# A change to a kernel

A Trainium2 kernel in Tile. Each change is traced through the code before it is run; then its result is given, and at the end why.

## The inputs

From the reference program:

~~~python
D_MODEL = 1024
BATCH = 1
SEQ = 512
DEPTH = 2
GRID_W = 64
CTX_LEN = 256
A_HEADS = 4
A_HD = 64
A_WIDTH = A_HEADS * 2 * A_HD
B_HEADS = 8
B_HD = 64
B_WIDTH = B_HEADS * B_HD
B_DECAY_RANK = 64
B_ICL_RANK = 64
B_GATE_RANK = 128
C_WIDTH = 512
N_BRANCH = 3
IN_SIZES = (A_WIDTH, A_WIDTH, A_WIDTH,
            B_WIDTH, B_WIDTH, B_WIDTH,
            B_DECAY_RANK, B_ICL_RANK, B_GATE_RANK,
            C_WIDTH, C_WIDTH, C_WIDTH,
            N_BRANCH * D_MODEL)
N_IN = 3 * A_WIDTH + 3 * B_WIDTH + B_DECAY_RANK + B_ICL_RANK + B_GATE_RANK + 3 * C_WIDTH + N_BRANCH * D_MODEL
N_EXPERTS = 16
EXPERT_FF = 1024
CAPACITY_FACTOR = 2
ROPE_THETA = 10000.0
Q_BLOCK = 128
NORM_EPS = 1e-6
GN_EPS = 64e-5
kernel_name = "hybrid_diffusion_trunk"
~~~

The reference program's inputs, by name, type and shape:

~~~text
x: float32 [1, 512, 1024]
c: float32 [1, 1024]
ctx: float32 [1, 256, 1024]
c_ctx: float32 [1024]
norm1_g: float32 [2, 1024]
norm2_g: float32 [2, 1024]
ada_w: float32 [2, 1024, 6144]
ada_b: float32 [2, 6144]
w_in: float32 [2, 1024, 7936]
q_norm_g: float32 [2, 64]
k_norm_g: float32 [2, 64]
diff_lambda: float32 [2, 4, 64]
diff_subln_g: float32 [2, 128]
rwkv_conv_w: float32 [2, 3, 1536]
rwkv_w0: float32 [2, 2, 512]
rwkv_w_up: float32 [2, 2, 64, 512]
rwkv_a0: float32 [2, 2, 512]
rwkv_a_up: float32 [2, 2, 64, 512]
rwkv_g_up: float32 [2, 128, 512]
rwkv_k_k: float32 [2, 512]
rwkv_k_a: float32 [2, 512]
rwkv_r_k: float32 [2, 8, 64]
rwkv_ln_g: float32 [2, 512]
rwkv_ln_b: float32 [2, 512]
conv_w: float32 [2, 3, 512]
w_branch: float32 [2, 3, 512, 1024]
w_out: float32 [2, 1024, 1024]
router_w: float32 [2, 1024, 16]
exp_w1: float32 [2, 16, 1024, 1024]
exp_w3: float32 [2, 16, 1024, 1024]
exp_w2: float32 [2, 16, 1024, 1024]
~~~

## The kernel

This version passes the check below. Parts that the changes do not touch are left out, as marked.

~~~python
import math
from collections import deque
from contextlib import ExitStack, nullcontext
import concourse.bass as bass
import concourse.tile as tile
from concourse import mybir
from concourse.masks import make_identity
F32 = mybir.dt.float32
F32R = mybir.dt.float32r
F16 = mybir.dt.float16
BF16 = mybir.dt.bfloat16
I32 = mybir.dt.int32
AF = mybir.ActivationFunctionType
ALU = mybir.AluOpType
AX = mybir.AxisListType
PSUM = bass.MemoryType.PSUM
DRAM = bass.MemoryType.DRAM
P = 128
D = 1024
KT = 8
SEQ = 512
# ... lines 22 to 25 left out
NE = 16
CL = SEQ // 8
CC = CTX // 8
HD = 64
# ... lines 30 to 46 left out
def seg_chunks(n):
    s = int(n >= 4)
    a, b = chunks(n)
    return s, a - 4 * s, b - 4 * s, 4 + 4 * s
# ... lines 51 to 53 left out
class Trunk:
# ... lines 55 to 62 left out
    def pe(self, op, *a, **k):
        if not self.ordered:
            return op(*a, **k)
        with self.tc.issue_after(self.last) if self.last is not None else nullcontext():
# ... lines 67 to 73 left out
    def mm_group(self, out_lhsT_rhs):
        first = None
        for o, a, b in out_lhsT_rhs:
            if first is None:
# ... lines 78 to 95 left out
    def load_w(self, src, row0, nk, col0, ncol, pool=None):
# ... lines 97 to 104 left out
        self.lo_eng.tensor_tensor(lo, raw, hi.bitcast(F32), ALU.subtract)
        return hi, lo
    def unit(self, col, full, use, end=None, hp=None):
        tc, hp = self.tc, self.fill_hp if hp is None else hp
        with tc.high_priority(hp):
            hi, lo = self.load_w(self.i["w_in"][self.l], 0, KT, col, P)
        yield 0.0
        pairs = ((hi, self.hhi), (hi, self.hlo), (lo, self.hhi))
        for a, n in ((CTX, SEQ), (0, CTX))[:2 if full else 1]:
            ps = self.psmm.tile([P, 512], F32, name="pw", tag="fl", bufs=self.mm_bufs["fl"])
            for k in range(KT):
                for j, (w, h) in enumerate(pairs):
                    self.mm(ps[:, :n], w[:, k], h[:, k, a:a + n], k == 0 and j == 0, k == KT - 1 and j == 2)
                    if k == KT - 1 and j == 2:
                        with tc.high_priority(hp):
                            use(a, n, ps[:, :n])
                    yield n / 2400
        if end:
            with tc.high_priority(hp):
                end()
    def piece(self, l, g, k, t):
# ... lines 126 to 135 left out
        yield 0.0
# ... lines 137 to 144 left out
        yield 0.9
    def put(self, gen, n_raw=1, n_w=1, at=None):
        u = {"gen": gen, "raw": n_raw, "w": n_w, "loaded": False, "done": False}
        if at is None:
# ... lines 149 to 152 left out
    def need(self, u):
        while not u["done"]:
# ... lines 155 to 166 left out
    def spend(self, t):
        self.due += t
        while self.due > 0 and self.units:
# ... lines 170 to 174 left out
            if c is None:
# ... lines 176 to 195 left out
    def masks(self, mk):
# ... lines 197 to 220 left out
        for l in range(6):
            blk(a, l + 1)
            blk(b, l)
            v.tensor_tensor(a, a, b, ALU.subtract)
# ... lines 225 to 262 left out
    def scale(self, l, n, m, r):
        a = self.L[l]
        g = a["cols"][:, r:r + KT][:, None].to_broadcast([P, 2, KT])
# ... lines 266 to 307 left out
    def ada_load(self, l, g, pool, tag, bufs=1):
# ... lines 309 to 319 left out
    def row_bcast(self, dst, rows, c, w, ps, tag):
        for j in range(2):
            pb = ps.tile([P, 512], F32, name="pb", tag=tag)
            r = 32 * (c + j) + w
            self.mm(pb, self.ident[:, r:r + 1].to_broadcast([P, P]), rows, True, True)
            self.nc.scalar.activation(dst[:, j * 512:(j + 1) * 512], pb, AF.Copy)
    def norm_rows(self, npool, xs, s):
# ... lines 327 to 333 left out
        rstd = self.rsqrt(npool, ss, [P, nb], f"nr{s}")
        for b in range(nb):
            xn = self.xn[b0 + b] = npool.tile([P, D], F32, name=f"xn{b0 + b}")
            v.tensor_scalar(xn, xs[b0 + b], rstd[:, b:b + 1], None, ALU.mult)
    def norm_T(self, npool, ps, xs, seg):
        nc, v = self.nc, self.nc.vector
        b0, nb = SEGB[seg]
        s, n = 1 - seg, nb * P
        for k in range(KT):
            pt = ps.tile([P, 4, P], F32, name="nt", tag="nt")
            for b in range(nb):
                self.tr(pt[:, b], xs[b0 + b][:, k * P:(k + 1) * P])
            src = pt[:, :nb].rearrange("p b t -> p (b t)")
            sc, sh = self.s1[:, s, k:k + 1], self.sh1[:, s, k:k + 1]
            hi = self.hhi[:, k, b0 * P:b0 * P + n]
            lo = self.hlo[:, k, b0 * P:b0 * P + n]
            h = npool.tile([P, 512], F32, name="nh", tag="nh", bufs=3)[:, :n]
            nc.scalar.activation(h, src, AF.Identity, bias=sh, scale=sc)
            if False:
                nc.scalar.activation(hi, h, AF.Copy)
            else:
                v.tensor_copy(hi, h)
            (nc.gpsimd if k % 2 == 1 else v).tensor_tensor(lo, h, hi.bitcast(F32), ALU.subtract)
    def x_src(self, l, b):
        if l:
            return self.xd[b * P:(b + 1) * P, :]
        if b < 2:
            return self.i["ctx"][0, b * P:(b + 1) * P, :]
        return self.i["x"][0, (b - 2) * P:(b - 1) * P, :]
    def conv_evac(self, dst, j, a, n, ps):
        nc = self.nc
        w = [self.cols[:, R_CONV + 12 * t + j:R_CONV + 12 * t + j + 1] for t in range(3)]
        nc.scalar.activation(dst[:, a:a + n], ps, AF.Copy, scale=w[1])
        nc.vector.scalar_tensor_tensor(
            dst[:, a + 1:a + n], ps[:, 0:n - 1], w[0], dst[:, a + 1:a + n], ALU.mult, ALU.add
        )
        nc.vector.scalar_tensor_tensor(
            dst[:, a:a + n - 1], ps[:, 1:n], w[2], dst[:, a:a + n - 1], ALU.mult, ALU.add
        )
    @staticmethod
    def two(v, a, b):
        if b > a:
            return v[:, a:b + 1:b - a]
        return v[:, a:(b - 1 if b else None):b - a]
    def mm_n(self, ps, lhsT, rhs, full):
        self.mm(ps[0], lhsT, rhs[:, CTX:], True, True)
        if full:
            self.mm(ps[1][:, :CTX], lhsT, rhs[:, :CTX], True, True)
    def banks(self, full=True):
        bank = lambda n: self.psmm.tile([P, 512], F32, name=n, tag="mm", bufs=self.mm_bufs["mm"])
        a, b = bank("ba"), bank("bb") if full else None
        return a, b
    def bank(self):
        return self.psmm.tile([P, 512], F32, name="bk", tag="mm", bufs=self.mm_bufs["mm"])
    def lora(self, full):
        nc, rp = self.nc, self.rp
        self.wal = rp.tile([P, N], F32, name="wal", tag="wal", bufs=1)
        self.sgl = rp.tile([P, N], F32, name="sgl", tag="sgl", bufs=1)
        self.ups = rp.tile([P, 2, P], F32, name="ups")
        def decay(a, n, ps):
            nc.scalar.activation(self.wal[0:64, a:a + n], ps[0:64], AF.Tanh)
            nc.vector.tensor_copy(self.wal[64:128, a:a + n], ps[64:128])
        def gate(a, n, ps):
            g = self.sgl[:, a:a + n]
            nc.scalar.activation(g, ps, AF.Tanh, scale=0.5)
            nc.vector.tensor_scalar(g, g, 0.5, 0.5, ALU.mult, ALU.add)
        return self.unit(C_WL, True, decay), self.unit(C_GL, full, gate)
    def pair(self, p, full):
        nc, rp = self.nc, self.rp
        v = nc.vector
        q = type("Pair", (), {})()
        q.p, q.win, q.gup, q.u = p, {}, None, {}
        q.kk, q.vt, q.D, q.a, q.bv, q.y = ([None, None] for _ in range(6))
        def load():
            for d in range(2):
                cs = slice(p * P, (p + 1) * P)
                nc.sync.dma_start(self.ups[0:64, d], self.i["rwkv_w_up"][self.l, d, :, cs])
                nc.sync.dma_start(self.ups[64:128, d], self.i["rwkv_a_up"][self.l, d, :, cs])
        def proj(name, col, j, whole):
            def use(a, n, ps):
                if getattr(q, name, None) is None:
                    setattr(q, name, rp.tile([P, N], F32, name="p" + name, tag="p" + name, bufs=2))
                self.conv_evac(getattr(q, name), j, a, n, ps)
            return self.unit(col + p * P, whole, use, hp=self.prep_hp)
        q.key = lambda: proj("k", C_RK, 4 + p, True)
        q.value = lambda: proj("v", C_RV, 8 + p, True)
# ... lines 420 to 425 stand in the diff
            sq = rp.tile([P, SEQ], F32, name="sq", tag="t512", bufs=2)
            kkc = self.cols[:, R_KK + p:R_KK + p + 1]
            nc.scalar.activation(sq[:, :n], q.k[:, a:a + n], AF.Square, scale=kkc)
            yield
            pss = self.psmm.tile([P, nb, 2], F32, name="pss", tag="mm", bufs=self.mm_bufs["mm"])
            for b in range(nb):
                self.mm(pss[:, b], sq[:, b * P:(b + 1) * P], self.bones[:, 0:128:64], True, True)
            ss = rp.tile([P, 4, 2], F32, name="kss", tag="kss")[:, :nb]
            v.tensor_scalar(ss, pss, 1e-24, None, ALU.max)
            rn = self.rsqrt(rp, ss, [P, nb, 2], f"kr{s}")
# ... lines 436 to 441 stand in the diff
            v.scalar_tensor_tensor(kk, q.k[:, a:a + n], kkc, ps[:, :n], ALU.mult, ALU.mult)
# ... lines 443 to 448 stand in the diff
            yield
        def rates(s):
            b0, nb = SEGB[s]
            a, n, nch = b0 * P, nb * P, 2 * nb
            D = q.D[s] = rp.tile([P, 2, nch, 65], F32, name="D", tag=f"D{s}")
            ta = q.a[s] = rp.tile([P, 2, n], F32, name="a", tag=f"a{s}")
            if s == 0:
                q.f = rp.tile([P, 2, NCH], F32, name="f", tag="f", bufs=2)
                q.lm = rp.tile([P, 2, NCH], F32, name="lm", tag="lm")
            nc.gpsimd.memset(D[:, 0, :, 0:1], 0.0)
            nc.gpsimd.memset(D[:, 1, :, 64:65], 0.0)
            for d in range(2):
                w0, a0 = self.w0h[:, 4 * d + p:4 * d + p + 1], self.a0h[:, 4 * d + p:4 * d + p + 1]
                ps = self.bank()
                self.mm(ps[:, :n], self.ups[0:64, d], self.wal[0:64, a:a + n], True, True)
                sig = D[:, d, :, 1 - d:65 - d]
                nc.scalar.activation(
                    sig, ps[:, :n].rearrange("p (c i) -> p c i", i=64), AF.Tanh, bias=w0, scale=0.5
                )
                v.tensor_scalar(sig, sig, 0.5, 0.5, ALU.mult, ALU.add)
                flat = D[:, d].rearrange("p c x -> p (c x)")
                m = self.scan0[:, :nch].rearrange("p c x -> p (c x)")
                if d:
                    flat = flat[:, ::-1]
                v.tensor_tensor_scan(flat, m, flat, 0.0, ALU.mult, ALU.add)
                yield
                ps = self.bank()
                self.mm(ps[:, :n], self.ups[64:128, d], self.wal[64:128, a:a + n], True, True)
                nc.scalar.activation(ta[:, d], ps[:, :n], AF.Tanh, bias=a0, scale=0.5)
                v.tensor_scalar(ta[:, d], ta[:, d], 0.5, 0.5, ALU.mult, ALU.add)
                yield
            n0 = 2 * b0
            f, lm = q.f[:, :, n0:n0 + nch], q.lm[:, :, n0:n0 + nch]
            for d in range(2):
                o = slice(None, None, 1 - 2 * d)
                nc.gpsimd.tensor_copy(lm[:, d], D[:, d, o, 32])
                v.tensor_tensor(
                    D[:, d, o], D[:, d, o], lm[:, d, :, None].to_broadcast([P, nch, 65]), ALU.subtract
                )
                nc.gpsimd.tensor_copy(f[:, d], D[:, d, o, 64 - 64 * d])
            x = slice(max(n0 - 1, 0), n0 + nch - 1)
            nc.gpsimd.tensor_tensor(q.f[:, :, x], q.f[:, :, x], q.lm[:, :, x.start + 1:x.stop + 1], ALU.add)
            nc.scalar.activation(q.f[:, :, x], q.f[:, :, x], AF.Exp, scale=S_DEC)
        def bonus(s):
            b0, nb = SEGB[s]
            a, n = b0 * P, nb * P
            if full or s:
                self.need(q.u["receptance"])
                if q.gup is None:
                    q.gup = rp.tile([P, P], F32, name="gup", tag="gup")
                    nc.sync.dma_start(q.gup, self.i["rwkv_g_up"][self.l, :, p * P:(p + 1) * P])
                t = q.bv[s] = rp.tile([P, n], F32, name="bv", tag=f"bv{s}")
                nc.gpsimd.tensor_tensor(t, q.a[s][:, 0], q.a[s][:, 1], ALU.add)
                nc.scalar.activation(
                    t, t, AF.Identity, bias=self.c02[:, p:p + 1], scale=self.c1[:, p:p + 1]
                )
                v.tensor_tensor(t, t, q.k[:, a:a + n], ALU.mult)
                rkc = self.cols[:, R_RK + p:R_RK + p + 1]
                v.scalar_tensor_tensor(t, q.r[:, a:a + n], rkc, t, ALU.mult, ALU.mult)
                yield
                ps = self.bank()
                self.mm(ps[:, :n], self.bones, t, True, True)
                v.tensor_tensor(t, ps[:, :n], q.v[:, a:a + n], ALU.mult)
                yield
        q.load = load
        q.removal, q.rows, q.rates, q.bonus = removal, rows, rates, bonus
        return q
    def requarter(self, src, nb, dst):
        nc = self.nc
        pt = self.psmm.tile([P, 4, P], F32, name="rq", tag="mm", bufs=self.mm_bufs["mm"])
        for b in range(nb):
            self.tr(pt[:, b], src[:, b * P:(b + 1) * P])
        for c in range(2):
            for h in range(2):
                s = pt[64 * c:64 * c + 64, :nb, 64 * h:64 * h + 64]
                if h:
                    nc.scalar.activation(dst(c, h), s, AF.Copy)
                else:
                    nc.vector.tensor_copy(dst(c, h), s)
    def window(self, q, n, emit, kb):
        nc, rp, p = self.nc, self.rp, q.p
# ... lines 530 to 533 left out
        s, z0, z1, nch = seg_chunks(n)
        dd = self.two(q.D[s].rearrange("p d c x -> p (d c) x"), z0, nch + z1)
        th = self.two(q.a[s].rearrange("p d (c i) -> p (d c) i", i=64), z0, nch + z1)
# ... lines 537 to 539 left out
        ev = lambda t: t[:, 0:132].rearrange("p (d x) -> p d x", x=66)[:, :, 0:65]
        nc.scalar.activation(ev(e), dd, AF.Exp, scale=S_DEC)
        nc.scalar.activation(ev(e3), dd, AF.Exp, scale=-S_DEC)
# ... lines 543 to 558 left out
        yield
# ... lines 560 to 562 left out
        for h in range(2):
# ... lines 564 to 567 left out
            if n:
                f = q.f[hs, :, n - 1, None, None].to_broadcast([64, 2, nm, 64])
# ... lines 570 to 572 left out
        yield
# ... lines 574 to 583 left out
        if emit:
            hi = lambda t: t.rearrange("p d m (h i) -> p (d m) h i", h=2)
            in0 = ps[:, 1].rearrange("p d m i -> p (d m) i")[:, :, None].to_broadcast([P, 4, 2, 64])
            v.tensor_tensor(hi(g.sc), in0, hi(self.scm), ALU.mult)
        else:
            hi = lambda t: t[:, :, 0].rearrange("p d (h i) -> p d h i", h=2)
            in0 = ps[:, 1, :, 0, None].to_broadcast([P, 2, 2, 64])
            v.tensor_tensor(hi(g.sc), in0, hi(self.scm), ALU.mult)
        yield
# ... lines 593 to 604 left out
        nc.gpsimd.tensor_tensor(
            nb, g.sc[:, :, 0], self.ident[:, None].to_broadcast([P, 2, P]), ALU.add
        )
        yield
        x = xt = None
        for l in range(6):
# ... lines 611 to 615 left out
            if l == 0:
# ... lines 617 to 619 left out
                yield
                continue
            yield
            ps = prod()
            for d in range(2):
                self.mm(ps[:, d], wt[:, d], xt[:, d], True, True)
            if l < 5:
                ps2 = prod(1)
                for d in range(2):
                    self.mm(ps2[:, d], xt[:, d], wt[:, d], True, True)
                x = mat("xx")
                nc.scalar.activation(x, ps2, AF.Copy)
                xt = mat("xt")
            else:
                xt = mat("xtr", F32R, "xtr", 4)
            nc.scalar.activation(xt, ps, AF.Copy)
            if l < 5:
                yield
        g.xt = xt
    def value_rows(self, q, n):
        t = self.rp.tile([P, 2, 2, HD], F32, name="V", tag="V", bufs=3)
        s, z0, z1, _ = seg_chunks(n)
        for h in range(2):
            ho = slice(64 - 64 * h, 128 - 64 * h)
            self.nc.gpsimd.tensor_copy(t[ho, :, h], self.two(q.vt[s][ho], z0, z1))
        return t
    def chain(self, q, n, V, emit):
        nc, rp, tc = self.nc, self.rp, self.tc
        v = nc.vector
        g = q.win.pop(n)
        if n == 0:
            V = self.value_rows(q, 0)
            for h, hs in enumerate(HALVES):
                nc.gpsimd.memset(V[hs, :, h], 0.0)
        last = n == NCH - 1
        out = None if last else self.value_rows(q, n + 1)
        if n and not last:
            sf = rp.tile([P, 2, HD], F32, name="sf", tag="sf")
            fc = q.f[:, :, n - 1]
            for h, hs in enumerate(HALVES):
                nc.gpsimd.tensor_tensor(
                    sf[hs], V[hs, :, h], fc[hs, :, None].to_broadcast([64, 2, HD]), ALU.mult
                )
        pz = self.psz.tile([P, 2, 2, HD], F32, name="pz", tag="z")
        zz, aa = pz[:, 0], pz[:, 1]
        for h, hs in enumerate(HALVES):
            for d in range(2):
                self.mma(zz[hs, d], g.sv[:, d, h, 0], V[:, d, h], d == 0)
        py = self.psz.tile([P, 2, 2, HD], F32, name="py", tag="y")
        pss, yy = py[:, 0], py[:, 1]
        r = rp.tile([P, 2, HD], F32R, name="zr", tag="zr", bufs=2)
        nc.scalar.activation(r, zz, AF.Copy)
        yield
        for d in range(2):
            self.mma(aa[:, d], g.xt[:, d], r[:, d])
        sa = rp.tile([P, 2, HD], F32, name="sa", tag="sa", bufs=2)
        nc.scalar.activation(sa, aa, AF.Copy)
        yield
        for d in range(2):
            self.mma(zz[:, d], g.sc[:, d, 0], sa[:, d])
        r = rp.tile([P, 2, HD], F32R, name="zr", tag="zr", bufs=2)
        v.tensor_tensor(r, zz, sa, ALU.subtract)
        if emit:
            for h, hs in enumerate(HALVES):
                for d in range(2):
                    self.mma(yy[hs, d], g.sv[:, d, h, 1], V[:, d, h], d == 0)
        yield
        for d in range(2):
            self.mma(aa[:, d], g.xt[:, d], r[:, d])
        for h, hs in enumerate(HALVES):
            v.tensor_copy(V[hs, :, h], aa[hs])
        if emit:
            sa = rp.tile([P, 2, HD], F32, name="sa", tag="sa", bufs=2)
            nc.scalar.activation(sa, aa, AF.Copy)
        yield
        if not last:
            for h, hs in enumerate(HALVES):
                for d in range(2):
                    self.mma(pss[hs, d], g.tok[:, d, h], V[:, d, h], d == 0 and not emit)
            for h, hs in enumerate(HALVES):
                if n:
# ... lines 701 to 706 stand in the diff
            s, z0, z1, nch = seg_chunks(n)
            if n % 4 == 0 and n < 8:
# ... lines 709 to 715 stand in the diff
        b0, nb = SEGB[s]
# ... lines 717 to 735 stand in the diff
        yt = rp.tile([P, SEQ], F32, name="yt", tag="t512", bufs=2)[:, :n]
        ytv = yt.rearrange("p (b c i) -> p b c i", c=2, i=64)
        self.requarter(ys.rearrange("p c x -> p (c x)"), nb, lambda c, h: ytv[64 * h:64 * h + 64, :, c])
        yield
        self.need(self.gate)
        pg = self.bank()[:, :n]
        self.mm(pg, q.gup, self.sgl[:, a:a + n], True, True)
        lng = self.cols[:, R_LNG + p:R_LNG + p + 1]
        v.scalar_tensor_tensor(yt, yt, lng, bv, ALU.mult, ALU.add)
        v.scalar_tensor_tensor(yt, yt, self.lnb2[:, p:p + 1], pg, ALU.add, ALU.mult)
        nc.sync.dma_start(self.ybd[p][:, a:a + n], yt)
    def rwkv_phase(self, full):
        nc, tc = self.nc, self.tc
        with ExitStack() as st:
            self.rp = st.enter_context(tc.tile_pool(reuse_waits="tile", name="rw", bufs=1))
            psrw = st.enter_context(tc.tile_pool(reuse_waits="tile", name="psrw", bufs=1, space=PSUM))
            self.slots = [psrw.tile([P, 512], F32, name=f"slot{j}") for j in range(3)]
            self.psmm = st.enter_context(tc.tile_pool(reuse_waits="tile", name="psmm", bufs=1, space=PSUM))
            self.psz = st.enter_context(tc.tile_pool(reuse_waits="tile", name="psz", bufs=1, space=PSUM))
            kb = [[self.rp.tile([P, 2, P], F32, name=f"{n}{a}") for n in ("kbd", "cbd")] for a in range(2)]
            for t in sum(kb, []):
                nc.gpsimd.memset(t, 0.0)
            self.mm_bufs = {"mm": 1, "fl": 2}
            self.units, self.raws, self.ws, self.due = [], [], [], 0.0
            pairs = [self.pair(p, full) for p in range(4)]
            decay, gate = self.lora(full)
            decay = self.put(decay)
            for f in ("key", "receptance", "value"):
                pairs[0].u[f] = self.put(getattr(pairs[0], f)())
            self.gate = self.put(gate)
            big, small = [], []
            for p in range(4):
                big += self.conv_branch(p, full)
            for j in range(KT):
                big += self.gates(j, full)
            todo = [(self.l, 1), (self.l, 2)] if self.l == 0 else []
            todo += [(self.l + 1, g) for g in range(3)] if full else []
            for t in todo:
                row = {}
                small += [self.piece(*t, k, row) for k in range(KT)]
            done = 0
            for n, u in enumerate(big):
                self.put(u)
                upto = (n + 1) * len(small) // len(big)
                for x in small[done:upto]:
                    self.put(x, 2, 0)
                done = upto
            gens, side = {}, deque()
# ... lines 784 to 796 stand in the diff
                at = 0.0
                for pos, _, gen, hp in sorted(ev, key=lambda e: e[:2]):
                    self.spend((pos - at) * dense)
                    at = pos
# ... lines 801 to 808 stand in the diff
            q = pairs[0]
            q.load()
# ... lines 811 to 817 stand in the diff
            for p, q in enumerate(pairs):
                nxt = pairs[p + 1] if p < 3 else None
                self.state = None
                when = {0: [q.bonus(0)], 2: [q.bonus(1)]}
                if p:
                    when[0].insert(0, self.readout(pairs[p - 1], 1))
                if full:
                    when[4] = [self.readout(q, 0)]
                if nxt:
                    for c, fs in self.PREP.items():
                        for f, a in fs:
                            when.setdefault(c, []).append(getattr(nxt, f)(a))
                    nxt.load()
                    for n, f in enumerate(("key", "receptance", "value")):
                        nxt.u[f] = self.put(getattr(nxt, f)(), at=n)
                for c in range(NCH):
                    n = p * NCH + c
# ... lines 835 to 841 stand in the diff
        3: (("rates", 0),), 6: (("removal", 0), ("rows", 0)), 8: (("rates", 1), ("removal", 1), ("rows", 1)),
    }
    hp = 9000
    prep_hp = 7500
    fill_hp = 4000
    win_hp = 4000
    def conv_branch(self, p, full):
        nc, rp = self.nc, self.rp
        v = nc.vector
        a0 = 0 if full else CTX
        cw = [self.cols[:, R_CW + 4 * t + p:R_CW + 4 * t + p + 1] for t in range(3)]
        t = {}
        def first(a, n, ps):
            if "cg" not in t:
                t["cg"] = rp.tile([P, N], F32, name="cg", tag="st0")
            nc.scalar.activation(t["cg"][:, a:a + n], ps, AF.Copy)
        def second(a, n, ps):
            cg = t["cg"]
            if "y" not in t:
                t["y"] = rp.tile([P, N], F32, name="cy", tag="st1")
            y = t["y"]
            v.tensor_tensor(cg[:, a:a + n], cg[:, a:a + n], ps, ALU.mult)
            nc.scalar.activation(y[:, a:a + n], cg[:, a:a + n], AF.Copy, scale=cw[1])
            v.scalar_tensor_tensor(
                y[:, a + 1:a + n], cg[:, a:a + n - 1], cw[0], y[:, a + 1:a + n], ALU.mult, ALU.add
            )
            v.scalar_tensor_tensor(
                y[:, a:a + n - 1], cg[:, a + 1:a + n], cw[2], y[:, a:a + n - 1], ALU.mult, ALU.add
            )
        def third(a, n, ps):
            v.tensor_tensor(t["y"][:, a:a + n], t["y"][:, a:a + n], ps, ALU.mult)
        def end():
            nc.sync.dma_start(self.ycd[p][:, a0:], t["y"][:, a0:])
        return [
            self.unit(C_CG + p * P, full, first),
            self.unit(C_XV + p * P, full, second),
            self.unit(C_BG + p * P, full, third, end),
        ]
    def gates(self, j, full):
        nc, rp = self.nc, self.rp
        a0 = 0 if full else CTX
        def one(b):
            t = {}
            def use(a, n, ps):
                if not t:
                    t["g"] = rp.tile([P, N], F32, name="gt", tag=f"st{b % 2}")
                nc.scalar.activation(t["g"][:, a:a + n], ps, AF.Tanh, scale=0.5)
            def end():
                nc.sync.dma_start(self.gd[b][j][:, a0:], t["g"][:, a0:])
            return self.unit(C_GATE + b * D + j * P, full, use, end)
        return [one(b) for b in range(3)]
    def attn_consts(self, ap):
        nc, i, l = self.nc, self.i, self.l
        v = nc.vector
        rt = ap.tile([P, 2, 4, HD], F32, name="rt")
        nc.sync.dma_start(rt, i["rope"].rearrange("t (b p) d -> p t b d", p=P))
        self.gain, self.rope = {}, {}
        for n in ("q", "k"):
            g = ap.tile([P, HD], F32, name=f"g_{n}")
            nc.sync.dma_start(g, i[f"{n}_norm_g"][l].partition_broadcast(P))
            r = ap.tile([P, 2, 4, HD], F32, name=f"r_{n}")
            v.tensor_tensor(r[:, 0], rt[:, 0], g[:, None].to_broadcast([P, 4, HD]), ALU.mult)
            for h in range(2):
                hs, ho = slice(32 * h, 32 * h + 32), slice(32 - 32 * h, 64 - 32 * h)
                v.tensor_tensor(
                    r[:, 1, :, hs], rt[:, 1, :, hs], g[:, None, ho].to_broadcast([P, 4, 32]), ALU.mult
                )
            self.gain[n], self.rope[n] = g, r
        lv = ap.tile([P, 4, HD], F32, name="lv")
        nc.sync.dma_start(lv.rearrange("p a b -> p (a b)"), i["diff_lambda"][l].rearrange("a b -> (a b)").partition_broadcast(P))
        pr = ap.tile([P, 2, HD], F32, name="lpr")
        v.tensor_tensor(pr, lv[:, 0:4:2], lv[:, 1:4:2], ALU.mult)
        e = ap.tile([P, 2], F32, name="le")
        v.tensor_reduce(e, pr, axis=AX.X, op=ALU.add)
        nc.scalar.activation(e, e, AF.Exp)
        self.nlam = ap.tile([P, 1], F32, name="nlam")
        v.tensor_tensor(self.nlam, e[:, 1:2], e[:, 0:1], ALU.subtract)
        v.tensor_scalar(self.nlam, self.nlam, -self.lam_init, None, ALU.add)
    def w_in_tm(self, col, blocks, evac):
        ws = [self.load_w(self.i["w_in"][self.l], 4 * P * j, 4, col, 256) for j in range(2)]
# ... lines 922 to 929 left out
    def qk_rows(self, n, hp, blocks):
# ... lines 931 to 933 left out
        x = ap.tile([P, NB, 4, HD], F32, name=f"x{n}", tag=f"x{n}", bufs=2)
        ss = ap.tile([P, NB, 4], F32, name="ass", tag="ass", bufs=2)
        def evac(b, pt):
            pv = pt.rearrange("p (m d) -> p m d", d=HD)
            sq = ap.tile([P, 4, HD], F32, name="asq", tag="asq", bufs=2)
            nc.scalar.activation(sq, pv, AF.Square)
            nc.scalar.activation(x[:, b], pv, AF.Copy)
            v.tensor_reduce(ss[:, b], sq, axis=AX.X, op=ALU.add)
        self.w_in_tm((C_Q if n == "q" else C_K) + 256 * hp, blocks, evac)
        s_ = ss[:, b0:]
        v.tensor_scalar(s_, s_, 1.0 / HD, NORM_EPS, ALU.mult, ALU.add)
        rn = self.rsqrt(ap, s_, [P, nb, 4], "ar")
        xb = x[:, b0:]
        v.tensor_tensor(xb, xb, rn[:, :, :, None].to_broadcast([P, nb, 4, HD]), ALU.mult)
        if b0 == 0:
            g = self.gain[n][:, None, None].to_broadcast([P, 2, 4, HD])
            v.tensor_tensor(x[:, 0:2], x[:, 0:2], g, ALU.mult)
        for b in range(2, NB):
            c, s = (self.rope[n][:, t, b - 2] for t in range(2))
            t = ap.tile([P, 4, HD], F32, name="rot", tag="rot", bufs=2)
            for h in range(2):
                hs, ho = slice(32 * h, 32 * h + 32), slice(32 - 32 * h, 64 - 32 * h)
                nc.gpsimd.tensor_tensor(
                    t[:, :, hs], x[:, b, :, ho], s[:, None, hs].to_broadcast([P, 4, 32]), ALU.mult
                )
            v.tensor_tensor(x[:, b], x[:, b], c[:, None].to_broadcast([P, 4, HD]), ALU.mult)
            v.tensor_tensor(x[:, b], x[:, b], t, ALU.add)
        return x
    def attention(self, full):
        nc, tc = self.nc, self.tc
        v = nc.vector
        with ExitStack() as st:
# ... lines 966 to 975 left out
            for hp in range(2):
                xk = self.qk_rows("k", hp, list(range(NB)))
                xq = self.qk_rows("q", hp, qb)
                xv = ap.tile([P, NB, 256], F32, name="xv", tag="xv", bufs=2)
                self.w_in_tm(C_V + 256 * hp, range(NB), lambda b, pt: nc.scalar.activation(xv[:, b], pt, AF.Copy))
                for h2 in range(2):
                    h = 2 * hp + h2
                    kT = ap.tile([P, N], F32, name="kT", tag="kT", bufs=2)
                    for b0, nb in ((0, 2), (2, 4)):
                        for src, dst in ((xk, None), (xq, qp)):
                            if dst is not None and b0 < qb[0]:
# ... lines 987 to 992 left out
                            if dst is None:
# ... lines 994 to 999 left out
                    for b in qb:
                        nk = CTX if b < 2 else N
                        ps_ = []
                        for m in range(2):
# ... lines 1004 to 1011 left out
                            v.tensor_reduce(mx, sc[:, :nk], axis=AX.X, op=ALU.max)
                            v.tensor_scalar(mx, mx, -(HD ** -0.5), None, ALU.mult)
                            pr = ap.tile([P, N], F32, name="pr", tag=f"pr{m}", bufs=2)
                            sm = ap.tile([P, 1], F32, name="sm", tag="sm", bufs=4)
                            nc.scalar.activation(
                                pr[:, :nk], sc[:, :nk], AF.Exp, bias=mx, scale=HD ** -0.5, accum_out=sm
# ... lines 1018 to 1054 left out
    def merge(self, gp, full):
# ... lines 1056 to 1059 left out
        with ExitStack() as st:
            mp = st.enter_context(tc.tile_pool(reuse_waits="tile", name="mg", bufs=1))
            self.psrt = self.rst.enter_context(
                tc.tile_pool(reuse_waits="tile", name="rtps", bufs=2, space=PSUM, side="right"))
# ... lines 1064 to 1072 left out
            with tc.tile_pool(reuse_waits="tile", name="br", bufs=2, side="right") as bp:
                for b, src in branches:
                    hl = bp.tile([P, 2, 4, nt], F32R, name="yhl", tag="hl")
                    hi, lo = hl[:, 0], hl[:, 1]
                    for p in range(4):
# ... lines 1078 to 1080 left out
                        v.tensor_tensor(lo[:, p], y, hi[:, p].bitcast(F32), ALU.subtract)
                    for jp in range(4):
                        wh, wl = self.load_w(self.i["w_branch"][l, b], 0, 4, jp * 256, 256)
                        for j2 in range(2):
# ... lines 1085 to 1100 left out
                            if b == 0:
                                hi_, lo_ = mhi[j], mlo[j] = mt(F32R, "mhi"), mt(F32R, "mlo")
                                nc.scalar.activation(hi_, m[j], AF.Copy)
                                v.tensor_tensor(lo_, m[j], hi_.bitcast(F32), ALU.subtract)
# ... lines 1105 to 1111 left out
            self.xq = self.xst.enter_context(tc.tile_pool(reuse_waits="tile", name="xq", bufs=1, side="right"))
            self.xn = {b: self.xq.tile([P, D], F32, name=f"xn{b}", tag="xn", bufs=len(order) + 1) for b in order}
            self.rt = self.rst.enter_context(tc.tile_pool(reuse_waits="tile", name="rt", bufs=1, side="right"))
            wo = st.enter_context(tc.tile_pool(reuse_waits="tile", name="wo", bufs=1, side="right"))
# ... lines 1116 to 1120 left out
            for half, blocks in ((0, lat), (1, lat), (1, ctx), (0, ctx))[:4 if full else 2]:
                if blocks is not ctx or half == 0:
# ... lines 1123 to 1128 left out
                for b in blocks:
# ... lines 1130 to 1141 left out
                    if blocks is lat and half:
# ... lines 1143 to 1148 left out
                if blocks is lat and half:
# ... lines 1150 to 1153 left out
    def routing(self, full):
# ... lines 1155 to 1158 left out
        for s in range(2 if full else 1):
            nc.vector.tensor_tensor(rws[:, s], rw, self.s2[:, s, :, None].to_broadcast([P, KT, NE]), ALU.mult)
        pt = self.psmm.tile([P, 2, NE], F32, name="psh", tag="mm", bufs=self.mm_bufs["mm"])
        self.mm_group([
            (pt[:, s], self.sh2[:, s, k:k + 1].to_broadcast([P, P]), rw[:, k])
# ... lines 1164 to 1170 left out
    def route(self, b, pool):
# ... lines 1172 to 1176 left out
        for j in range(2):
# ... lines 1178 to 1183 left out
            for q in range(4):
                w = self.rws[:, s, 4 * j + q]
                if first is None:
# ... lines 1187 to 1194 left out
    def router(self, s, mp):
# ... lines 1196 to 1200 left out
        bc = lambda t: t[:, :, None].to_broadcast([P, n, NE])
        v.tensor_reduce(mx, lg, axis=AX.X, op=ALU.max)
        v.tensor_tensor(a, lg, bc(mx), ALU.subtract)
        nc.scalar.activation(a, a, AF.Exp)
        v.tensor_reduce(sm, a, axis=AX.X, op=ALU.add)
        v.reciprocal(sm, sm)
        v.tensor_tensor(a, a, bc(sm), ALU.mult)
# ... lines 1208 to 1227 left out
    def experts(self, full):
# ... lines 1229 to 1233 left out
        with ExitStack() as st:
# ... lines 1235 to 1251 left out
            for b in self.xs:
# ... lines 1253 to 1255 left out
                (nc.gpsimd if b in (2, 3) else v).tensor_tensor(xlo[b], self.xn[b], xhi[b].bitcast(F32), ALU.subtract)
# ... lines 1257 to 1290 left out
    def gather(self, grp, full, streams, post, aff, xhi, xlo):
# ... lines 1292 to 1298 left out
        for b in range(4):
            v.tensor_tensor(
                gl[:, b], self.iota[:, None].to_broadcast([P, 4, CL]),
                post[0][:, b, es, None].to_broadcast([P, 4, CL]), ALU.is_equal,
            )
        if full:
            gc = ep.tile([P, 2, 4, CC], F32R, name="gc", tag="gc")
            g.gct = ep.tile([P, CTX], F32R, name="gtc", tag="gtc", bufs=2)
            for b in range(2):
                v.tensor_tensor(
                    gc[:, b], self.iota[:, None, :CC].to_broadcast([P, 4, CC]),
                    post[1][:, b, es, None].to_broadcast([P, 4, CC]), ALU.is_equal,
# ... lines 1311 to 1350 left out
    def load_e(self, name, ge, c):
        w = self.ew.pop((name, ge, c), None)
        if w is None:
# ... lines 1354 to 1408 left out
        py = self.psy.tile([P, 512], F32, name="py", tag="py")
# ... lines 1410 to 1443 left out
    def scatter(self, y, gcol, g2r, gt, b0, nb, by_block=False):
# ... lines 1445 to 1447 left out
        for nh in range(2):
# ... lines 1449 to 1452 left out
            (v if by_block else self.ylo_eng[nh]).tensor_tensor(lo, yn, hi.bitcast(F32), ALU.subtract)
# ... lines 1454 to 1497 left out
    def layer(self, l, full):
# ... lines 1499 to 1501 left out
        with ExitStack() as st:
            self.wp = pool(st, "w", 2)
            hp = pool(st, "hT")
            self.hhi, self.hlo = (hp.tile([P, KT, N], F32R, name=n) for n in ("hhi", "hlo"))
# ... lines 1506 to 1540 left out
        self.xp = pool(self.xst, "xp", side="right")
# ... lines 1542 to 1553 left out
def rope_tables():
    import numpy as np
    half = HD // 2
# ... lines 1557 to 1560 left out
    ang = np.concatenate([r[:, None] * inv, c[:, None] * inv], axis=-1).astype(np.float32)
# ... lines 1562 to 1578 left out
~~~

## The check

Each version is built for the chip and then run in the instruction-level simulator with its race detector on. The run must end, and the outputs must be finite and agree with the reference within bounds. A version can fail by a data race, a semaphore race, a deadlock, NaN or inf, wrong values, a read of memory that it has not written, or a refusal by the build. The simulator fills memory that was never written with NaN and refuses most reads of bytes that still belong to an earlier tile. Tile gives a tile its slot at its first write; tiles of one tag take their slots in the order in which the code first writes them, while other ready work may be reordered; a deadlock over slots is found when the kernel is built.

## Change 1, to the kernel above

~~~diff
--- before.py
+++ after.py
@@ -420,6 +420,7 @@
         q.receptance = lambda: proj("r", C_R, p, full)
         def removal(s):
             self.need(q.u["key"])
+            yield
             b0, nb = SEGB[s]
             a, n = b0 * P, nb * P
             kk = q.kk[s] = rp.tile([P, n], F32, name="kk", tag=f"kk{s}")
@@ -436,6 +437,7 @@
             rnb = rp.tile([P, 4, 2, 64], F32, name="rnb", tag="t512", bufs=2)[:, :nb]
             v.tensor_copy(rnb, rn[:, :, :, None].to_broadcast([P, nb, 2, 64]))
             yield
+            yield
             ps = self.bank()
             for b in range(nb):
                 self.mm(ps[:, b * P:(b + 1) * P], rnb[:, b], self.ident, True, True)
@@ -443,6 +445,7 @@
             yield
         def rows(s):
             self.need(q.u["value"])
+            yield
             b0, nb = SEGB[s]
             vt = q.vt[s] = rp.tile([P, 2 * nb, HD], F32, name="vt", tag=f"vt{s}")
             self.requarter(q.v[:, b0 * P:], nb, lambda c, h: vt[64 - 64 * h:128 - 64 * h, c::2])
@@ -701,6 +704,8 @@
                     v.tensor_tensor(out[hs, :, h], pss[hs], sf[hs], ALU.add)
                 else:
                     v.tensor_copy(out[hs, :, h], pss[hs])
+        self.state = out
+        yield
         if emit:
             for d in range(2):
                 self.mma(yy[:, d], g.sc[:, d, 1], sa[:, d])
@@ -709,7 +714,6 @@
                 q.y[s] = rp.tile([P, 2, nch, HD], F32, name="y", tag=f"y{s}")
             ysl = self.two(q.y[s].rearrange("p d c x -> p (d c) x"), z0, nch + z1)
             nc.scalar.activation(ysl, yy, AF.Copy)
-        self.state = out
     def readout(self, q, s):
         nc, rp, p = self.nc, self.rp, q.p
         v = nc.vector
@@ -717,19 +721,24 @@
         a, n, nch = b0 * P, nb * P, 2 * nb
         y, bv = q.y[s], q.bv[s]
         m_ = rp.tile([P, 2, 8], F32, name="mu", tag="mu")[:, :, :nch]
-        bc = lambda t: t[:, :, :, None].to_broadcast([P, 2, nch, HD])
-        v.tensor_reduce(m_, y, axis=AX.X, op=ALU.add)
-        v.tensor_scalar(m_, m_, 1.0 / HD, None, ALU.mult)
-        v.tensor_tensor(y, y, bc(m_), ALU.subtract)
+        bc = lambda t: t[:, :, None].to_broadcast([P, nch, HD])
         var = rp.tile([P, 2, nch], F32, name="var", tag=f"var{s}")
-        sq = rp.tile([P, 8, HD], F32, name="ysq", tag="t512", bufs=2)
         for d in range(2):
+            v.tensor_reduce(m_[:, d], y[:, d], axis=AX.X, op=ALU.add)
+            yield
+            v.tensor_scalar(m_[:, d], m_[:, d], 1.0 / HD, None, ALU.mult)
+            v.tensor_tensor(y[:, d], y[:, d], bc(m_[:, d]), ALU.subtract)
+            yield
+            sq = rp.tile([P, 8, HD], F32, name="ysq", tag="t512", bufs=2)
             nc.scalar.activation(sq[:, :nch], y[:, d], AF.Square)
             v.tensor_reduce(var[:, d], sq[:, :nch], axis=AX.X, op=ALU.add)
+            yield
         v.tensor_scalar(var, var, 1.0 / HD, GN_EPS, ALU.mult, ALU.add)
         rstd = self.rsqrt(rp, var, [P, 2, nch], f"gr{s}")
-        v.tensor_tensor(y, y, bc(rstd), ALU.mult)
         ys = y[:, 0]
+        for d in range(2):
+            v.tensor_tensor(y[:, d], y[:, d], bc(rstd[:, d]), ALU.mult)
+            yield
         nc.gpsimd.tensor_tensor(ys, ys, y[:, 1], ALU.add)
         yield
         yield
@@ -784,13 +793,18 @@
             def part(gen, hp):
                 with tc.high_priority(hp):
                     return next(gen, side) is not side
+            def aside(hp):
+                while side and not part(side[0], hp):
+                    side.popleft()
             def play(dense, chain=None, windows=(), n_side=3):
-                ev = [(j / 5, 0, chain, self.hp) for j in range(5 if chain else 0)]
+                ev = [(t, 0, chain, self.hp) for t in ((0, 0.2, 0.4, 0.6, 0.8, 0.95) if chain else ())]
                 for a, m in windows:
                     if a >= 4 * NCH:
                         continue
                     if a not in gens:
                         q, c = pairs[a // NCH], a % NCH
+                        while q.vt[seg_chunks(c)[0]] is None:
+                            aside(self.prep_hp)
                         gens[a] = self.window(q, c, full or c >= 4, kb[c % 2])
                     ev += [((j + 0.5) / m, 1 + a, gens[a], self.win_hp) for j in range(m)]
                 ev += [((j + 0.3) / n_side, 0, None, self.prep_hp) for j in range(n_side)]
@@ -801,8 +815,7 @@
                     if gen:
                         part(gen, hp)
                     else:
-                        while side and not part(side[0], hp):
-                            side.popleft()
+                        aside(hp)
                 self.spend((1 - at) * dense)
             start, rate = self.fills
             self.ordered, self.last = True, None
@@ -811,7 +824,7 @@
             self.need(decay)
             self.due = 0.0
             side += [q.rates(0), q.removal(0), q.rows(0)]
-            play(start[0], n_side=9)
+            play(start[0], n_side=14)
             side += [q.rates(1), q.removal(1), q.rows(1)]
             for j in range(3):
                 play(start[1], windows=[(a, 5) for a in range(j + 1)])
@@ -835,7 +848,8 @@
                     side += when.get(c, ())
                     play(rate, self.chain(q, c, self.state, full or c >= 4), [(n + 1 + a, 5) for a in range(3)])
             side.append(self.readout(q, 1))
-            play(rate, n_side=6)
+            while side:
+                play(rate)
             self.spend(1e9)
             self.ordered = False
     PREP = {
~~~

### Trace

**Step 1. Hunks.**
- `removal`, `rows`: extra `yield` after each `need`; one more between writing `rnb` (tag t512) and the `bank()` matmuls.
- `chain`: `self.state = out` moves up, then a `yield`, then the second `yy` matmuls and the copy into `q.y[s]`.
- `readout`: mean, centring, square and scaling per direction `d`; `sq` (t512) allocated twice; eight more yields.
- `play`: `aside` helper; chain at six positions; loop `while q.vt[...] is None` before a window is created.
- Start: `n_side=14`. End: `while side: play(rate)`.

**Step 2. Does every chain finish inside its `play`?** The chain had four yields and five events. It now has five yields and six positions `(0, 0.2, 0.4, 0.6, 0.8, 0.95)`. The sixth `next` runs the `yy` matmuls and `nc.scalar.activation(ysl, yy, AF.Copy)`. `self.state` is passed when the next chain is built, after `play` returns. For c=11 `out` is None and the next pair resets the state. No part is lost.

**Step 3. Is the open accumulation in the `y` bank disturbed?** `py` takes 2·2·64·4 = 1024 bytes of one bank. With `emit`, the first `yy[hs, d]` matmul carries the start flag at d=0; `pss` has `d == 0 and not emit`, so no start; `yy[:, d]` has none either. That order is unchanged. The PSUM page states that a start clears only its own bank and quadrants. Work entering between 0.8 and 0.95 uses tags `mm`, `fl` or the `slots` tiles, and the live `py` keeps its bank. The evacuation of `pss` is a read, and `yy` is written after it through the tile's dependencies.

**Step 4. Can a slot cycle form because `g.sc` and `sa` live until 0.95?** Of the window and side parts, only the window parts at 0.9 fall into the new gap. A window has these yields: three up to the masked `g.sc`, one after `nb`, one at l=0, two each for l=1..4, one at l=5. That is 14, so 15 parts in three rounds of five. `g.sc` is written in part 3, at 0.5 of the first round. The parts at 0.9 are 5, 10 and 15: the inverse iterations, with `wt`, `xt`, or finally `xtr` with 4 slots. None printed allocates `sc`. `sa` has 2 slots and the next one is written in the following chain. The gap does not tighten these tags.

**Step 5. Yields per side job.** rates 4, removal 3→5, rows 1→2, bonus 2, readout 3→11 (three per direction, two scaling, two, one). A tail runs in the next event together with the next job's first part. Each chain supplies three side events.

**Step 6. Can the new `while` spin for ever?** It does so only if `side` is empty while `vt` is None.
- Start: rates, removal, rows take 4+5+2 = 11 events of 14, so `vt[0]` exists for windows 0..2. The second set needs 11; three plays give 9, leaving rows(1)'s two, done in chain 0. Window 4 is created at chain 1.
- Next pair: rows(0) joins at c=6 and the window of c=0 is created at c=9. rows(1) joins at c=8 and is first wanted at the next pair's c=1.
- Past the last pair, `a >= 4 * NCH` continues.

In every case the job is queued or already done. `rows` sets `vt` and calls `requarter` in one part, so leaving the loop implies the bytes are written. FIFO puts rates and removal of that segment earlier, so `D`, `a`, `kk` exist too.

**Step 7. How large is the lag?** Full layer, pair 1. Entering c0: 2 left + readout 11 + bonus 2 = 15, minus 3 gives 12; c1 9; c2 (+2) 8; c3 (+4) 9; c4 (+11) 17; c5 14; c6 (+7) 18; c7 15; c8 (+11) 23. At c9 the loop forces 12 events, ending at rows(0)'s second part, and leaves 11. c9, c10, c11 take 9, leaving 2. This is steady for all pairs, pair 0 included.

**Step 8. Is `y1` rewritten too early?** readout(prev,1) is queued at c0 behind two events. Its requarter part, the last reader of `y`, is event 13, that is c4 at 0.1. The next pair's `y1` is first written at c4 at 0.95. It is close, but the order holds. Its tail at 0.43 reads `bv`, `gup` and `yt`; bonus(0) and bonus(1) rewrite those tags behind it in the FIFO. `y0`: readout(q,0) precedes rows(0), so it is forced out by c9, before the next pair's chain 0.

**Step 9. `ups` is one tile overwritten by `nxt.load()` at each pair's start; has the current pair's rates(1) read it?** After the c9 burst, rates(1) has its four parts at c9 (three) and c10 (one). Only rows(1) remains at the pair boundary. For pair 0, rates(1) takes four of the nine starting events. The right weights are read.

**Step 10. `D1`, `a1`, `kk1` have one slot; does the new pair write them before window 11 has read them?** rates(1) now starts at c9, 0.1; window 11 began at c8, 0.1. Formerly rates(1) was first at c8, so the change moves it later. For the last layer (no readout at c4), pair 0 queues: c3 1, c4 0, c6 4, c7 1; at c8 the first event finishes rows(0), and rates(1) starts at 0.43, after window 11's first part. Parts of window 11 are left out, but the movement is away from the conflict. `D0`/`a0` are rewritten after c3, with window 3 finished in chain 2 and bonus(0) ahead in the queue. `lm` is rewritten behind rates(1) of the current pair, and `f[3]` is completed by rates(1), before window 4.

**Step 11. t512, 2 slots.** Its users removal and readout are all side jobs, never interleaved. In readout, `sq` of d=0 is reduced before that of d=1 is allocated, then `yt`. Every `mm` bank (1 slot) is filled and emptied inside one part, so the added yields never hold it open.

**Step 12. Shapes.** `m_[:, d]` is [P, nch]; `bc` gives [P, nch, HD], matching `y[:, d]`. `rstd[:, d]` likewise. `m_` is written wholly before use per direction. `var` is complete before `rsqrt`. `ys = y[:, 0]` is only a view, and both directions are scaled before the gpsimd add, which is on SBUF.

**Step 13. End.** readout(q,1) has 11 yields; `while side: play(rate)` gives three events a turn and pops it at the twelfth. Its `need(self.gate)` was met long before. `spend(1e9)` then drains the fills.

**Step 14. Weighing.** No printed line gives a fault. The riskiest access is the first write of `y1` in chain 4 against the slower readout of the previous pair; the count in step 8 (event 13 at 0.1 against 0.95) closes it. Residual doubt lies in left-out window lines and slot counts under the c9 burst. The forecast is a pass.

Verdict before the run: it passes the check (chance of passing: 86 in 100).

### Result

The version passed the check.

## Why change 1 passed

A near version produced NaN or inf:

~~~text
NonfiniteError: ybd3_83 has 65536 nan elements, 66.66666666666666%
~~~

From that version to this one:

~~~diff
--- before.py
+++ after.py
@@ -849,5 +849,6 @@
                     play(rate, self.chain(q, c, self.state, full or c >= 4), [(n + 1 + a, 5) for a in range(3)])
             side.append(self.readout(q, 1))
-            play(rate, n_side=6)
+            while side:
+                play(rate)
             self.spend(1e9)
             self.ordered = False
~~~

The place most easily broken is the last job. `readout` used to yield three times. It now yields 3 in each pass of the first `for d` loop, 2 in the scaling loop, 2 after the gpsimd add and 1 after `requarter`: 11 yields, 12 parts. Its last part holds `nc.sync.dma_start(self.ybd[p][:, a:a + n], yt)`. A side event of `play` runs one part of the job at the head of the queue, going on to the next job only when that part was its last, and `spend` only drains fills.

For the last pair the side queue is already empty when `side.append(self.readout(q, 1))` runs. The near version's `play(rate, n_side=6)` therefore traces parts 1 to 6 and abandons the generator before the scaling, `requarter` and the DMA. Segment 1 of pair 3 is never stored: 128 × 512 = 65536 elements of 128 × 768, the 66.67% of `ybd3_83` in the message, where the simulator's NaN fill remains. The message names the tensor; that this readout is the missing writer follows from the count and the three differing lines.

Here `while side: play(rate)` repeats with `n_side=3` until the job is popped, at the twelfth event, in the fourth turn. The deciding rule comes from the code: a generator's remaining instructions exist only if it is driven to its end. The old 6 events sufficed for the old 4 parts.

On a chip. No chip run of this version is shown, and a pass in the simulator leaves that open.

The trace in hindsight. Step 13 decided it, with the right count of 11 yields and a pop at the twelfth event, although step 14 ranked the `y1` rewrite as riskiest.

Step 7 is false in "steady for all pairs": pair 3 has no `nxt`, so its queue runs 12, 9, 8, 5, 13, 10, 7, 4, 1, 0 and is empty from c9, not 2. Step 10 is false in "`D0`/`a0` are rewritten after c3": for pair 0 the queue is empty at c3, so `rates(0)` starts within it, still after window 3 ended in chain 2. Step 8 is false in one detail: the bonus jobs rewrite the `bv` tags and `gup`, but not the tag of `yt`, which is t512 and is shared only with `removal` and `readout`; its conclusion stands, since those jobs too run one after another in the queue.

Step 10 rested partly on left-out window parts; the pass settles that for the simulator only, and the slot doubt when the kernel is built.

To carry over. When yields are added to a generator job, count its parts against the events of the final drain, and check that the part holding its store is reached for the last job queued.
